# A change to a kernel

A Trainium2 kernel in raw Bass for eight cores. Each change is traced through the code before it is run; then its result is given, and at the end why.

## The inputs

From the reference program:

~~~python
D_MODEL = 1024
BATCH = 16
SEQ = 4096
DEPTH = 2
HEAD_DIM = 64
ATTN_WIDTH = D_MODEL // 2
N_Q_HEADS = ATTN_WIDTH // HEAD_DIM
N_KV_HEADS = max(N_Q_HEADS // 4, 1)
Q_PER_KV = N_Q_HEADS // N_KV_HEADS
KV_WIDTH = N_KV_HEADS * HEAD_DIM
WINDOW = 128
BLOCK = 128
CHUNK = 128
SGU_GROUP_DIM = 128
SGU_WIDTH = D_MODEL // 2
SGU_GROUPS = SGU_WIDTH // SGU_GROUP_DIM
ALPHA = (2.0 * DEPTH) ** 0.25
BETA = (8.0 * DEPTH) ** -0.25
LN_EPS = 1e-5
SPLITS = (ATTN_WIDTH, KV_WIDTH, KV_WIDTH, ATTN_WIDTH,
          SGU_WIDTH, SGU_WIDTH, SGU_WIDTH, D_MODEL, D_MODEL)
IN_COLS = sum(SPLITS)
kernel_name = "hybrid_swa_sink_sgu_gated_deepnorm"
def setup_inputs(seed: int = 0) -> dict:
    key = jax.random.key(seed)
    ks = jax.random.split(key, 16)
    L, D = DEPTH, D_MODEL
    x = jax.random.normal(ks[0], (BATCH, SEQ, D), jnp.float32)
    ln_in_g = 1.0 + 0.05 * jax.random.normal(ks[1], (D,), jnp.float32)
    ln_in_b = 0.02 * jax.random.normal(ks[2], (D,), jnp.float32)
    col_scale = jnp.concatenate([
        jnp.ones((ATTN_WIDTH + KV_WIDTH,), jnp.float32),
        jnp.full((KV_WIDTH,), BETA, jnp.float32),
        jnp.ones((ATTN_WIDTH,), jnp.float32),
        jnp.full((SGU_WIDTH,), BETA, jnp.float32),
        jnp.ones((2 * SGU_WIDTH + 2 * D,), jnp.float32)])
    w_in = jax.random.normal(ks[3], (L, D, IN_COLS), jnp.float32) * (D ** -0.5) * col_scale
    b_in = 0.02 * jax.random.normal(ks[4], (L, IN_COLS), jnp.float32)
    sinks = 0.5 * jax.random.normal(ks[5], (L, N_Q_HEADS), jnp.float32)
    vn_g = 1.0 + 0.05 * jax.random.normal(ks[6], (L, SGU_WIDTH), jnp.float32)
    vn_b = 0.02 * jax.random.normal(ks[7], (L, SGU_WIDTH), jnp.float32)
    w_s = jax.random.normal(ks[8], (L, SGU_GROUPS, CHUNK, CHUNK), jnp.float32) * (CHUNK ** -0.5)
    b_s = 1.0 + 0.1 * jax.random.normal(ks[9], (L, SGU_GROUPS, CHUNK), jnp.float32)
    p_a = jax.random.normal(ks[10], (L, ATTN_WIDTH, D), jnp.float32) * (ATTN_WIDTH ** -0.5) * BETA
    p_b = jax.random.normal(ks[11], (L, SGU_WIDTH, D), jnp.float32) * (SGU_WIDTH ** -0.5) * BETA
    w_out = jax.random.normal(ks[12], (L, D, D), jnp.float32) * (D ** -0.5) * BETA
    b_out = 0.02 * jax.random.normal(ks[13], (L, D), jnp.float32)
    ln_g = 1.0 + 0.05 * jax.random.normal(ks[14], (L, D), jnp.float32)
    ln_b = 0.02 * jax.random.normal(ks[15], (L, D), jnp.float32)
    return {"x": x, "ln_in_g": ln_in_g, "ln_in_b": ln_in_b, "w_in": w_in, "b_in": b_in,
            "sinks": sinks, "vn_g": vn_g, "vn_b": vn_b, "w_s": w_s, "b_s": b_s,
            "p_a": p_a, "p_b": p_b, "w_out": w_out, "b_out": b_out,
            "ln_g": ln_g, "ln_b": ln_b}
~~~

## The kernel

This version passes the check below. Parts that the changes do not touch are left out, as marked.

~~~python
import contextlib
import numpy as np
import concourse.bass as bass
import concourse.mybir as mybir
from concourse.bass_utils import run_bass_kernel_spmd
F32 = mybir.dt.float32
BF16 = mybir.dt.bfloat16
AF = mybir.ActivationFunctionType
ALU = mybir.AluOpType
D = 1024
ALPHA = 4.0 ** 0.25
EPS = 1e-5
BIG = 3.0e38
R_SLOTS = 4
N_CORES = 8
S_Q, S_KV, S_VB, S_U, S_GB, S_GA, S_RA, S_RB, S_PB, S_PA, S_WO = 0, 1, 2, 3, 4, 5, 6, 8, 10, 11, 12
N_SLAB = 14
B_Q, B_K, B_U, B_GB, B_GA, B_R, N_BIAS = 0, 4, 5, 9, 13, 17, 33
class _Op:
    __slots__ = ("eng", "fn", "reads", "writes", "chan", "deps", "signal", "ticket", "idx")
    def __init__(self, eng, fn, reads, writes, chan):
        self.eng, self.fn, self.reads, self.writes, self.chan = eng, fn, reads, writes, chan
        self.deps = []
        self.signal = False
        self.ticket = 0
class Prog:
    ENGS = ("pe", "act", "dve", "pool", "sp")
    def __init__(self):
        self.ops = []
        self.last_w = {}
        self.readers = {}
        self.chan_count = {}
        self.chan_batch = {}
    def add(self, eng, fn, reads=(), writes=(), chan=None, batch=False):
        op = _Op(eng, fn, tuple(reads), tuple(writes), chan)
        deps = set()
        for k in op.reads:
            w = self.last_w.get(k)
            if w is not None:
                deps.add(w)
        for k in op.writes:
            w = self.last_w.get(k)
            if w is not None:
                deps.add(w)
            for r in self.readers.get(k, ()):
                deps.add(r)
        deps.discard(op)
        op.deps = list(deps)
        for k in op.reads:
            self.readers.setdefault(k, []).append(op)
        for k in op.writes:
            self.last_w[k] = op
            self.readers[k] = []
        if chan is not None:
            self.chan_count[chan] = self.chan_count.get(chan, 0) + 1
            op.ticket = self.chan_count[chan]
            self.chan_batch[chan] = batch
        op.idx = len(self.ops)
        self.ops.append(op)
        return op
    def emit(self, nc, es):
# ... lines 62 to 72 left out
        esem = {e: es.enter_context(nc.semaphore("e_" + e)) for e in self.ENGS if cnt[e] > 0}
        csem = {c: es.enter_context(nc.semaphore("c_%d" % i)) for i, c in enumerate(self.chan_count)}
        def event(d):
            if d.chan is not None:
                n = self.chan_count[d.chan] if self.chan_batch[d.chan] else d.ticket
                return csem[d.chan], 16 * n
            return esem[d.eng], d.ticket
# ... lines 80 to 112 left out
        with nc.Block() as block:
            @block.tensor
            def _(e):
                run("pe", e)
            @block.scalar
            def _(e):
                run("act", e)
            @block.vector
            def _(e):
                run("dve", e)
            @block.gpsimd
            def _(e):
                run("pool", e)
            @block.sync
            def _(e):
                run("sp", e)
def build(n_tok, seq_len):
    assert n_tok % 1024 == 0 and seq_len % 512 == 0
    NT = n_tok // 512
    SEQT = seq_len // 512
    nc = bass.Bass("TRN2", target_bir_lowering=False)
    es = contextlib.ExitStack()
    P = Prog()
    def dram(name, shape, dt=F32, kind="ExternalInput"):
        return nc.dram_tensor(name, list(shape), dt, kind=kind).ap()
    x_d = dram("x", [n_tok, D])
    y_d = dram("y", [n_tok, D], kind="ExternalOutput")
    wpk = dram("wpk", [2, N_SLAB, 128, 4096])
    cst = dram("cst", [128, 2 * N_BIAS + 48 + 8])
    gbr = dram("gbr", [6, D])
    bout_d = dram("bout", [2, D])
    vbb_d = dram("vbb", [2, 512])
    vb_d = dram("vb", [2, 128])
    sinks_d = dram("sinks", [1, 2 * 2 * 4])
    wsT_d = dram("wsT", [2, 128, 512])
    vnb_d = dram("vnb", [2, 512])
    bs_d = dram("bs", [2, 512])
    ws = [dram("ws%d" % l, [N_SLAB, 128, 4096], BF16, kind="Internal") for l in range(2)]
    def sb(name, shape, dt=F32):
        return es.enter_context(nc.sbuf_tensor(name, list(shape), dt))
    ring = sb("ring", [128, R_SLOTS, 4096], BF16)
    xres = sb("xres", [128, 2, 4, D])
    stg = sb("stg", [128, 2, D])
    xbf = sb("xbf", [128, 4, D], BF16)
    xT = sb("xT", [128, 8, 512], BF16)
    qT = sb("qT", [128, 4, 4, 128], BF16)
    kpad = [sb("kpad%d" % l, [128, 2, 640], BF16) for l in range(2)]
    vcur = sb("vcur", [128, 4, 128], BF16)
    vprev = [sb("vprev%d" % l, [128, 5, 128], BF16) for l in range(2)]
    gaT = sb("gaT", [128, 4, 512], BF16)
    uT = sb("uT", [128, 4, 512], BF16)
    gbT = sb("gbT", [128, 4, 512], BF16)
    tRa = sb("tRa", [128, 8, 512], BF16)
    tRb = sb("tRb", [128, 8, 512], BF16)
    vbg = sb("vbg", [128, 4, 512])
    vnh = sb("vnh", [128, 4, 512], BF16)
    PT = sb("PT", [128, 8, 512], BF16)
    rec = sb("rec", [128, 512])
    t1 = sb("t1", [128, 512])
    mixed = sb("mixed", [128, 2, 512])
    gb = sb("gb", [128, 6, D])
    Cc = [sb("Cc%d" % l, [128, 4, 128]) for l in range(2)]
    mcur = sb("mcur", [128, 512], BF16)
    mprev = [sb("mprev%d" % l, [128, 2, 512], BF16) for l in range(2)]
    vbb = [sb("vbb%d" % l, [128, 512], BF16) for l in range(2)]
    vbc = [sb("vbc%d" % l, [128, 128]) for l in range(2)]
    wT_bf = [sb("wTbf%d" % l, [128, 4, 128], BF16) for l in range(2)]
    ident_bf = sb("ident_bf", [128, 128], BF16)
    ones_bf = sb("ones_bf", [128, 64], BF16)
    row0 = sb("row0", [128, 128], BF16)
    cs = sb("cs", [128, 2 * N_BIAS + 48 + 8])
    halfb = sb("halfb", [128, 2, 16])
    bigrow = sb("bigrow", [128, 1])
    rowmask = sb("rowmask", [128, 1])
    neghalf = sb("neghalf", [128, 2])
    sink_sb = sb("sink_sb", [1, 16])
    ones_f = sb("ones_f", [1, 128])
    st = sb("st", [128, 4, 12])
    mv = {k: sb("mv_" + k, [128, 4, 2]) for k in ("p", "i0", "i1", "v")}
    sm = {k: sb("sm_" + k, [128, 3, 4]) for k in ("p", "i0", "i1", "v")}
    def bfm(l, c):
        return cs[:, l * N_BIAS + c:l * N_BIAS + c + 1]
    def gTc(i, kc):
        o = 2 * N_BIAS + i * 8 + kc
        return cs[:, o:o + 1]
    def vng(l, g):
        o = 2 * N_BIAS + 48 + l * 4 + g
        return cs[:, o:o + 1]
    ps = [es.enter_context(nc.psum_tensor("ps%d" % i, [128, 512], F32)) for i in range(8)]
    psT = ps[7][:].bitcast(BF16)
    BD, BO = 5, 6
    POOLS = {"A": [0, 1], "S": [2, 3, 4, 7], "W": [0, 1, 2, 3, 4]}
    bank_ctr = {}
    def next_bank(pool):
        lst = POOLS[pool]
        c = bank_ctr.get(pool, 0)
        bank_ctr[pool] = c + 1
        return lst[c % len(lst)]
    def mm(out, lhsT, rhs, start, stop, reads, writes):
        P.add("pe", lambda e: e.matmul(out, lhsT, rhs, start=start, stop=stop), reads, writes)
    def act(out, in_, func, reads, writes, bias=None, scale=None):
        kw = {}
        if bias is not None:
            kw["bias"] = bias
        if scale is not None:
            kw["scale"] = scale
        P.add("act", lambda e: e.activation(out=out, in_=in_, func=func, **kw), reads, writes)
    def tt(eng, out, in0, in1, op, reads, writes):
        P.add(eng, lambda e: e.tensor_tensor(out=out, in0=in0, in1=in1, op=op), reads, writes)
    def ts(eng, out, in0, s1, op0, reads, writes, s2=None, op1=None):
        if op1 is None:
            P.add(eng, lambda e: e.tensor_scalar(out=out, in0=in0, scalar1=s1, scalar2=None, op0=op0), reads, writes)
        else:
            P.add(eng, lambda e: e.tensor_scalar(out=out, in0=in0, scalar1=s1, scalar2=s2, op0=op0, op1=op1),
                  reads, writes)
    def stt(out, in0, s, op0, in1, op1, reads, writes):
        P.add("dve", lambda e: e.scalar_tensor_tensor(out=out, in0=in0, scalar=s, in1=in1, op0=op0, op1=op1),
              reads, writes)
    def copy(eng, out, in_, reads, writes):
        P.add(eng, lambda e: e.tensor_copy(out=out, in_=in_), reads, writes)
    def memset(eng, ap, v, writes):
        P.add(eng, lambda e: e.memset(ap, v), (), writes)
    def dma(eng, out, in_, reads, writes, chan, batch=False):
        P.add(eng, lambda e: e.dma_start(out=out, in_=in_), reads, writes, chan=chan, batch=batch)
    def aff(ap, pattern, op, cm, key):
        P.add("pool", lambda e: e.affine_select(out=ap, in_=ap, pattern=pattern, compare_op=op, fill=0.0,
                                                 base=0, channel_multiplier=cm), (key,), (key,))
    for j in range(4):
        dma("sp", xres[:, 0, j, :], x_d[j * 128:(j + 1) * 128, :], (), (("xres", 0, j),), ("xr", 0, j))
    dma("sp", cs[:], cst, (), (("cs",),), "c_cs")
    dma("sp", gb[:, 0, :], gbr[0].partition_broadcast(128), (), (("gb", 0),), "c_g0")
    dma("sp", gb[:, 1, :], gbr[1].partition_broadcast(128), (), (("gb", 1),), "c_g0b")
    dma("sp", sink_sb[:], sinks_d, (), (("sink",),), "c_sk")
    for l in range(2):
        dma("sp", vbc[l][:], vb_d[l].partition_broadcast(128), (), (("vbc", l),), ("c_vbc", l))
    memset("dve", ident_bf[:], 1.0, (("ident",),))
    memset("dve", neghalf[:], -0.5, (("neghalf",),))
    aff(ident_bf[:], [[1, 128]], ALU.is_equal, -1, ("ident",))
    def cvt(l, s):
        n = 2048 if s == S_KV else 4096
        dma("pool", ws[l][s][:, 0:n], wpk[l, s][:, 0:n], (), (("cvt", l, s),), ("cvt", l, s), batch=True)
    for s in range(2):
        cvt(0, s)
    memset("dve", bigrow[:], 0.0, (("bigrow",),))
    memset("dve", bigrow[0:1, :], BIG, (("bigrow",),))
    memset("dve", rowmask[:], 1.0, (("rowmask",),))
    memset("dve", rowmask[0:1, :], 0.0, (("rowmask",),))
    memset("dve", ones_bf[:], 1.0, (("ones_bf",),))
    memset("dve", ones_f[:], 1.0, (("ones_f",),))
    memset("dve", row0[:], 0.0, (("row0",),))
    memset("dve", row0[0:1, :], 1.0, (("row0",),))
    for l in range(2):
        memset("dve", kpad[l][:], 0.0, (("kpad", l),))
        memset("dve", vbb[l][:], 0.0, (("vbb", l),))
    memset("dve", mcur[:], BIG, (("mcur",),))
    aff(mcur[:].rearrange("p (g t) -> p g t", g=4), [[0, 4], [1, 128]], ALU.is_ge, -1, ("mcur",))
    for l in range(2):
        memset("dve", mprev[l][:], BIG, (("mprev", l),))
        aff(mprev[l][:].rearrange("p h (g t) -> p (h g) t", g=4), [[0, 8], [-1, 128]], ALU.is_gt, 1, ("mprev", l))
    for s in range(2, N_SLAB):
        cvt(0, s)
    act(sink_sb[:], sink_sb[:], AF.Exp, (("sink",),), (("sink",),))
    for l in range(2):
        for h in range(8):
            hk, g = h // 4, h % 4
            ts("dve", mprev[l][0:1, hk, g * 128:(g + 1) * 128], ones_f[:],
               sink_sb[0:1, l * 8 + h:l * 8 + h + 1], ALU.mult, (("sink",), ("ones_f",)), (("mprev", l),))
        ts("dve", halfb[:, l, :], cs[:, l * N_BIAS + B_R:l * N_BIAS + B_R + 16], 0.5, ALU.mult,
           (("cs",),), (("halfb", l),))
    def setup_late():
        for i in range(2, 6):
            dma("sp", gb[:, i, :], gbr[i].partition_broadcast(128), (), (("gb", i),), ("c_g", i))
        for l in range(2):
            w = vbg[:, l, :]
            wk = ("vbg", l)
            vbk = ("vbg", 2 + l)
            dma("sp", w, wsT_d[l], (), (wk,), ("c_ws", l))
            dma("sp", vbg[:, 2 + l, :], vnb_d[l].partition_broadcast(128), (), (vbk,), ("c_vn", l))
            dma("sp", mixed[:, l, :], bs_d[l].partition_broadcast(128), (), (("mixed", l),), ("c_bs", l))
            dma("sp", t1[0:1, :] if l == 0 else rec[0:1, :], vbb_d[l:l + 1, :], (),
                (("t1",) if l == 0 else ("rec",),), ("c_vbb", l))
            aff(w.rearrange("p (g t) -> p g t", g=4), [[0, 4], [1, 128]], ALU.is_ge, -1, wk)
            copy("dve", wT_bf[l][:].rearrange("p g t -> p (g t)"), w, (wk,), (("wT", l),))
            b = BD if l == 0 else BO
            for g in range(4):
                mm(ps[b][:, g * 128:(g + 1) * 128], vbg[:, 2 + l, g * 128:(g + 1) * 128], w[:, g * 128:(g + 1) * 128],
                   True, True, (wk, vbk), (("ps", b),))
            tt("dve", Cc[l][:].rearrange("p g t -> p (g t)"), ps[b][:], mixed[:, l, :], ALU.add,
               (("ps", b), ("mixed", l)), (("Cc", l),))
            copy("dve", vbb[l][0:1, :], t1[0:1, :] if l == 0 else rec[0:1, :],
                 (("t1",) if l == 0 else ("rec",),), (("vbb", l),))
    def resid_bias(l):
        src = stg[:, l, :]
        dma("sp", src, bout_d[l].partition_broadcast(128), (), (("stg", l),), ("c_bo", l))
        i = 2 * l + 1
        stt(gb[:, i, :], src, 1.0 / ALPHA, ALU.mult, gb[:, i, :], ALU.add, (("stg", l), ("gb", i)), (("gb", i),))
    stages = []
    for i in range(NT // 2):
        stages += [(2 * i, 0), (2 * i + 1, 0), (2 * i, 1), (2 * i + 1, 1)]
    NS = len(stages)
    slab_seq = []
    for s, (t, l) in enumerate(stages):
        slab_seq += [(l, S_Q), (l, S_KV)]
        if s > 0:
            pl = stages[s - 1][1]
            slab_seq += [(pl, S_WO), (pl, S_WO + 1)]
        slab_seq += [(l, k) for k in (S_VB, S_U, S_GB, S_GA, S_RA, S_RA + 1, S_RB, S_RB + 1, S_PB, S_PA)]
    slab_seq += [(stages[-1][1], S_WO), (stages[-1][1], S_WO + 1)]
    wst = {"load": 0, "cur": 0}
    def issue_load():
        n = wst["load"]
        if n >= len(slab_seq):
            return
        wst["load"] = n + 1
        l, s = slab_seq[n]
        slot = n % R_SLOTS
        w = 2048 if s == S_KV else 4096
        dma("sp", ring[:, slot, 0:w], ws[l][s][:, 0:w], (("cvt", l, s),), (("ring", slot),), ("ring", slot))
    def acquire(l, s, ahead=0):
        n = wst["cur"] + ahead
        assert slab_seq[n] == (l, s), (slab_seq[n], l, s)
        return n % R_SLOTS
    def release(n=1):
        for _ in range(n):
            wst["cur"] += 1
            issue_load()
    def slab8(slot, w=512):
        return ring[:, slot, 0:8 * w].rearrange("p (k c) -> p k c", k=8)
    def slab4(slot):
        return ring[:, slot, :].rearrange("p (k c) -> p k c", k=4)
    def ln_stats(k, j, src, skey):
        P.add("dve", lambda e: e.bn_stats(out=st[:, j, 0:6], in_=src[:, 0:512]), (skey,), (("st", j),))
        P.add("dve", lambda e: e.bn_stats(out=st[:, j, 6:12], in_=src[:, 512:1024]), (skey,), (("st2", j),))
        P.add("dve", lambda e: e.bn_aggr(out=mv[k][:, j, :], in_=st[:, j, :]), (("st", j), ("st2", j)), (("mv", k, j),))
    def ln_rstd(k, j0, eps):
        js = (j0, j0 + 1)
        ts("dve", sm[k][:, 0, j0:j0 + 2], mv[k][:, j0:j0 + 2, 1], eps, ALU.add,
           tuple(("mv", k, j) for j in js), (("sm0", k, j0),))
        tt("pool", sm[k][:, 1, j0:j0 + 2], sm[k][:, 0, j0:j0 + 2], neghalf[:], ALU.pow,
           (("sm0", k, j0), ("neghalf",)), (("sm1", k, j0),))
    def ln_bias(k, j0):
        js = (j0, j0 + 1)
        stt(sm[k][:, 2, j0:j0 + 2], mv[k][:, j0:j0 + 2, 0], -1.0, ALU.mult, sm[k][:, 1, j0:j0 + 2], ALU.mult,
            tuple(("mv", k, j) for j in js) + (("sm1", k, j0),), (("sm2", k, j0),))
    def ln_apply(k, j, out, okey, src, skey):
        j0 = j & ~1
        act(out, src, AF.Identity, (skey, ("sm1", k, j0), ("sm2", k, j0)), (okey,),
            bias=sm[k][:, 2, j:j + 1], scale=sm[k][:, 1, j:j + 1])
    def ln_gb(buf, j, gi, after=None):
        d = xres[:, buf, j, :]
        key = ("xres", buf, j)
        tt("pool", d, d, gb[:, gi, :], ALU.mult, (key, ("gb", gi)), (key,))
        tt("pool", d, d, gb[:, gi + 1, :], ALU.add, (key, ("gb", gi + 1)), (key,))
        if after is not None:
            after()
    def transposes(kc2, gi):
        for h in range(2):
            kc = 2 * kc2 + h
            for j in range(4):
                o = psT[:, h * 512 + j * 128:h * 512 + (j + 1) * 128]
                i = xbf[:, j, kc * 128:(kc + 1) * 128]
                P.add("pe", (lambda o, i: lambda e: e.transpose(out=o, in_=i, identity=ident_bf[:]))(o, i),
                      (("xbf", j), ("ident",)), (("ps", 7),))
        for h in range(2):
            kc = 2 * kc2 + h
            act(xT[:, kc, :], psT[:, h * 512:(h + 1) * 512], AF.Identity, (("ps", 7), ("cs",)), (("xT", kc),),
                bias=gTc(gi + 1, kc), scale=gTc(gi, kc))
    XT = tuple(("xT", kc) for kc in range(8))
    def fm_tile(slot, col, pool, w=512):
        b = next_bank(pool)
        sl = slab8(slot, w)
        for kc in range(8):
            mm(ps[b][:], sl[:, kc, col * 128:(col + 1) * 128], xT[:, kc, :], kc == 0, kc == 7,
               (("ring", slot), ("xT", kc)), (("ps", b),))
        return b
    def region_qkv(s):
        t, l = stages[s]
        first = t % SEQT == 0
        slot = acquire(l, S_Q)
        for c in range(4):
            b = fm_tile(slot, c, "W")
            act(qT[:, :, c, :], ps[b][:].rearrange("p (j q) -> p j q", j=4), AF.Identity, (("ps", b), ("cs",)),
                (("qT", c),), bias=bfm(l, B_Q + c))
        release()
        slot = acquire(l, S_KV)
        if not first:
            copy("pool", kpad[l][:, :, 0:128], kpad[l][:, :, 512:640], (("kpad", l),), (("kpad", l),))
            copy("pool", vprev[l][:, 0, :], vprev[l][:, 4, :], (("vprev", l),), (("vprev", l),))
        b = fm_tile(slot, 0, "W", 256)
        for hk in range(2):
            r = slice(64 * hk, 64 * hk + 64)
            act(kpad[l][r, hk, 128:640], ps[b][r, :], AF.Identity, (("ps", b), ("cs",)), (("kpad", l),),
                bias=cs[r, l * N_BIAS + B_K:l * N_BIAS + B_K + 1])
        b = next_bank("W")
        sl = slab8(slot, 256)
        for j in range(4):
            for kc in range(8):
                mm(ps[b][:, j * 128:(j + 1) * 128], xT[:, kc, j * 128:(j + 1) * 128], sl[:, kc, 128:256],
                   kc == 0, kc == 7, (("ring", slot), ("xT", kc)), (("ps", b),))
        tt("dve", vcur[:], ps[b][:].rearrange("p (j d) -> p j d", j=4),
           vbc[l][:].unsqueeze(1).to_broadcast([128, 4, 128]), ALU.add, (("ps", b), ("vbc", l)), (("vcur",),))
        ts("dve", vprev[l][:, 1:5, :], vcur[:], rowmask[:, 0:1], ALU.mult, (("vcur",), ("rowmask",)),
           (("vprev", l),))
        release()
    def region_out(s, hooks):
        t, l = stages[s]
        buf = t % 2
        last = l == 1
        MT = tuple(("tRb", m) for m in range(8))
        so = [acquire(l, S_WO), acquire(l, S_WO + 1, 1)]
        gi = 2 * (l + 1)
        def second(j):
            if not last:
                ln_apply("p", j, xbf[:, j, :], ("xbf", j), xres[:, buf, j, :], ("xres", buf, j))
            ln_apply("p", j, xres[:, buf, j, :], ("xres", buf, j), xres[:, buf, j, :], ("xres", buf, j))
        def third(j):
            def out_dma():
                r0 = t * 512 + j * 128
                dma("sp", y_d[r0:r0 + 128, :], xres[:, buf, j, :], (("xres", buf, j),), (("y", t, j),),
                    ("yo", buf, j))
            ln_gb(buf, j, gi, out_dma if last else None)
        for j in range(4):
            for h in range(2):
                b = next_bank("W")
                sl = slab8(so[h])
                for kc in range(8):
                    mm(ps[b][:], tRb[:, kc, j * 128:(j + 1) * 128], sl[:, kc, :], kc == 0, kc == 7,
                       (("ring", so[h]),) + MT, (("ps", b),))
                z = xres[:, buf, j, h * 512:(h + 1) * 512]
                stt(z, z, 2.0 * ALPHA, ALU.mult, ps[b][:], ALU.add, (("xres", buf, j), ("ps", b)),
                    (("xres", buf, j),))
            ln_stats("p", j, xres[:, buf, j, :], ("xres", buf, j))
            if j % 2 == 1:
                ln_rstd("p", j - 1, 4.0 * EPS)
            if j == 3:
                ln_bias("p", 0)
                second(0)
                second(1)
        release(2)
        hooks.setdefault(("vb", 0), []).append(lambda: (ln_bias("p", 2), third(0)))
        hooks.setdefault(("vb", 1), []).append(lambda: second(2))
        hooks.setdefault(("vb", 2), []).append(lambda: (second(3), third(1)))
        hooks.setdefault(("u", 0), []).append(lambda: third(2))
        hooks.setdefault(("u", 2), []).append(lambda: third(3))
    def run_hooks(hooks, k):
        for f in hooks.get(k, ()):
            f()
# ... lines 460 to 462 left out
        def load(j):
            r0 = t1_ * 512 + j * 128
            dma("sp", stg[:, j % 2, :], x_d[r0:r0 + 128, :], (), (("stg", j % 2),), ("stg", j % 2))
        def stats(j0):
            for j in (j0, j0 + 1):
                ln_stats(k, j, stg[:, j % 2, :], ("stg", j % 2))
            ln_rstd(k, j0, EPS)
        def apply(j0):
            ln_bias(k, j0)
            for j in (j0, j0 + 1):
                ln_apply(k, j, xbf[:, j, :], ("xbf", j), stg[:, j % 2, :], ("stg", j % 2))
# ... lines 474 to 479 left out
    def resid_hooks(s, hooks):
        t, l = stages[s]
        buf, k = t % 2, "i%d" % (t % 2)
        def load(j):
            r0 = t * 512 + j * 128
            dma("sp", xres[:, buf, j, :], x_d[r0:r0 + 128, :], (), (("xres", buf, j),), ("xr", buf, j))
        def fin(j):
            d, key = xres[:, buf, j, :], ("xres", buf, j)
            ln_apply(k, j, d, key, d, key)
            ln_gb(buf, j, 0)
        for j in range(4):
            hooks.setdefault(("gb", j), []).append((lambda j: lambda: load(j))(j))
            hooks.setdefault(("r", 2 + 4 * j), []).append((lambda j: lambda: fin(j))(j))
    def region_mid(s, hooks):
# ... lines 494 to 496 left out
        def vb_norm(j0):
            for j in (j0, j0 + 1):
                ts("dve", vnh[:, j, :], vbg[:, j, :], mv["v"][:, j, 0:1], ALU.subtract,
                   (("vbg", j), ("mv", "v", j), ("sm1", "v", j0)), (("vnh", j),),
                   s2=sm["v"][:, 1, j:j + 1], op1=ALU.mult)
# ... lines 502 to 518 left out
            b = fm_tile(slot, c, "W")
# ... lines 520 to 526 left out
        def sgu(g):
            b = next_bank("S")
            for j in range(4):
                mm(ps[b][:, j * 128:(j + 1) * 128], vnh[:, j, g * 128:(g + 1) * 128], wT_bf[l][:, g, :], True, True,
                   (("vnh", j), ("wT", l)), (("ps", b),))
            mi = g % 2
            stt(mixed[:, mi, :].rearrange("p (j t) -> p j t", j=4), ps[b][:].rearrange("p (j t) -> p j t", j=4),
                vng(l, g), ALU.mult, Cc[l][:, g, :].unsqueeze(1).to_broadcast([128, 4, 128]), ALU.add,
                (("ps", b), ("cs",), ("Cc", l)), (("mixed", mi),))
        def ybm(g):
            tt("dve", gbT[:, g, :], mixed[:, g % 2, :], uT[:, g, :], ALU.mult, (("mixed", g % 2), ("uT", g)),
               (("gbT", g),))
        slot = acquire(l, S_GB)
        for c in range(4):
            b = fm_tile(slot, c, "W")
            act(gbT[:, c, :], ps[b][:], AF.Silu, (("ps", b), ("cs",)), (("gbT", c),), bias=bfm(l, B_GB + c))
            tt("pool", uT[:, c, :], uT[:, c, :], gbT[:, c, :], ALU.mult, (("uT", c), ("gbT", c)), (("uT", c),))
            run_hooks(hooks, ("gb", c))
        release()
        slot = acquire(l, S_GA)
        for c in range(4):
            b = fm_tile(slot, c, "W")
            act(gaT[:, c, :], ps[b][:], AF.Silu, (("ps", b), ("cs",)), (("gaT", c),), bias=bfm(l, B_GA + c))
            sgu(c)
            if c >= 1:
                ybm(c - 1)
            run_hooks(hooks, ("ga", c))
        ybm(3)
        release()
    def region_attn(s, hooks):
        t, l = stages[s]
        first = t % SEQT == 0
        def scores(j, hk):
            for kb in ((1,) if (first and j == 0) else (0, 1)):
                b = next_bank("S")
                mm(ps[b][:], kpad[l][:, hk, (j + kb) * 128:(j + kb + 1) * 128],
                   qT[:, j, :, :].rearrange("p c q -> p (c q)"), True, True,
                   (("kpad", l),) + tuple(("qT", c) for c in range(4)), (("ps", b),))
                pi = (j % 2) * 4 + hk * 2 + kb
                act(PT[:, pi, :], ps[b][:], AF.Exp, (("ps", b),), (("PT", pi),), scale=0.125)
                if kb == 0:
                    stt(PT[:, pi, :], PT[:, pi, :], bigrow[:, 0:1], ALU.max, mprev[l][:, hk, :], ALU.min,
                        (("PT", pi), ("bigrow",), ("mprev", l)), (("PT", pi),))
                else:
                    tt("dve", PT[:, pi, :], PT[:, pi, :], mcur[:], ALU.min, (("PT", pi), ("mcur",)), (("PT", pi),))
        def pv(j):
            no_prev = first and j == 0
            kbs = (1,) if no_prev else (0, 1)
            for kb in kbs:
                for hk in range(2):
                    pi = (j % 2) * 4 + hk * 2 + kb
                    mm(ps[BD][64 * hk:64 * hk + 64, :], ones_bf[:], PT[:, pi, :], kb == kbs[0],
                       kb == 1 and not no_prev, (("PT", pi), ("ones_bf",)), (("ps", BD),))
            if no_prev:
                for hk in range(2):
                    mm(ps[BD][64 * hk:64 * hk + 64, :], ones_bf[0:1, :], mprev[l][0:1, hk, :], False, True,
                       (("mprev", l), ("ones_bf",)), (("ps", BD),))
            for kb in kbs:
                for hk in range(2):
                    pi = (j % 2) * 4 + hk * 2 + kb
                    v = vprev[l][:, j, :] if kb == 0 else vcur[:, j, :]
                    mm(ps[BO][64 * hk:64 * hk + 64, :], v[:, 64 * hk:64 * hk + 64], PT[:, pi, :], kb == kbs[0],
                       kb == 1, (("PT", pi), ("vprev", l) if kb == 0 else ("vcur",)), (("ps", BO),))
            P.add("dve", lambda e: e.reciprocal(out=rec[:], in_=ps[BD][:]), (("ps", BD),), (("rec",),))
            tt("dve", t1[:], ps[BO][:], rec[:], ALU.mult, (("ps", BO), ("rec",)), (("t1",),))
            ga = gaT[:, :, j * 128:(j + 1) * 128]
            GK = tuple(("gaT", c) for c in range(4))
            tt("dve", ga, t1[:].rearrange("p (c q) -> p c q", c=4), ga, ALU.mult, (("t1",),) + GK, GK)
        events = {}
        for j in range(4):
            events.setdefault(4 * j - 1, []).append((lambda j: lambda: scores(j, 0))(j))
            events.setdefault(4 * j, []).append((lambda j: lambda: scores(j, 1))(j))
            events.setdefault(4 * j + 2, []).append((lambda j: lambda: pv(j))(j))
        for f in events.get(-1, ()):
            f()
        for i in range(16):
            if i % 4 == 0:
                slot = acquire(l, S_RA + i // 4)
            b = fm_tile(slot, i % 4, "A")
            dst, dk = (tRa, "tRa") if i < 8 else (tRb, "tRb")
            act(dst[:, i % 8, :], ps[b][:], AF.Tanh, (("ps", b), ("halfb", l)), ((dk, i % 8),),
                bias=halfb[:, l, i:i + 1], scale=0.5)
            for f in events.get(i, ()):
                f()
            run_hooks(hooks, ("r", i))
            if i % 4 == 3:
                release()
    def region_merge(s):
        t, l = stages[s]
        gi = None
        if s + 1 < NS:
            gi = 2 * stages[s + 1][1]
        for which, src, dst, key in ((S_PB, gbT, tRb, "tRb"), (S_PA, gaT, tRa, "tRa")):
            slot = acquire(l, which)
            sl = slab4(slot)
            skey = "gbT" if which == S_PB else "gaT"
            for m in range(8):
                b = next_bank("W")
                for kc in range(4):
                    mm(ps[b][:], sl[:, kc, m * 128:(m + 1) * 128], src[:, kc, :], kc == 0, kc == 3,
                       (("ring", slot), (skey, kc)), (("ps", b),))
                stt(dst[:, m, :], dst[:, m, :], 1.0, ALU.add, ps[b][:], ALU.mult, ((key, m), ("ps", b)), ((key, m),))
                if which == S_PA:
                    tt("pool", tRb[:, m, :], tRa[:, m, :], tRb[:, m, :], ALU.add, (("tRa", m), ("tRb", m)),
                       (("tRb", m),))
                elif m % 2 == 1 and gi is not None:
                    transposes(m // 2, gi)
            release()
# ... lines 635 to 645 left out
    resid_bias(0)
    resid_bias(1) if False else None
    setup_late()
    for j in range(4):
# ... lines 650 to 654 left out
    for s in range(NS):
        hooks = {}
        region_qkv(s)
        if s > 0:
            region_out(s - 1, hooks)
        if s + 1 < NS and stages[s + 1][1] == 0:
            lnin_hooks(s, hooks)
        if stages[s][1] == 0 and s > 0:
            resid_hooks(s, hooks)
        region_mid(s, hooks)
        region_attn(s, hooks)
        region_merge(s)
    hooks = {}
    region_out(NS - 1, hooks)
    for k in (("vb", 0), ("vb", 1), ("vb", 2), ("u", 0), ("u", 2)):
        run_hooks(hooks, k)
    P.emit(nc, es)
    es.close()
    return nc
_CACHE = {}
def _get_nc(n_tok, seq_len):
    key = (n_tok, seq_len)
    if key not in _CACHE:
        _CACHE[key] = build(n_tok, seq_len)
    return _CACHE[key]
_HEADS = np.array([(p // 64 * 4 + c) * 64 + p % 64 for c in range(4) for p in range(128)])
def _slab(cols):
    n = cols.shape[1]
    return cols.reshape(8, 128, n).transpose(1, 0, 2).reshape(128, 8 * n)
def _pack_layer(w_in, p_a, p_b, w_out):
    kv = _slab(w_in[:, 512:768])
    out = [_slab(w_in[:, 0:512][:, _HEADS]), np.concatenate([kv, np.zeros_like(kv)], axis=1),
           _slab(w_in[:, 1792:2304]), _slab(w_in[:, 1280:1792]), _slab(w_in[:, 2304:2816]),
           _slab(w_in[:, 768:1280][:, _HEADS])]
    out += [_slab(w_in[:, 2816 + i * 512:2816 + (i + 1) * 512]) for i in range(4)]
    out.append(p_b.reshape(4, 128, D).transpose(1, 0, 2).reshape(128, 4 * D))
    out.append(p_a[_HEADS].reshape(4, 128, D).transpose(1, 0, 2).reshape(128, 4 * D))
    out += [_slab(w_out[:, i * 512:(i + 1) * 512]) for i in range(2)]
    return np.stack(out)
def _fm(v):
    return v.reshape(-1, 128).T
def _bias_layer(b):
    return np.concatenate([_fm(b[0:512][_HEADS]), _fm(b[512:640]), _fm(b[1280:1792]), _fm(b[2304:2816]),
                           _fm(b[768:1280][_HEADS]), _fm(b[2816:4864])], axis=1)
def _run(x, p, n_cores=N_CORES):
    B, S, _ = x.shape
# ... lines 701 to 705 left out
    cst = np.concatenate([_bias_layer(p["b_in"][0]), _bias_layer(p["b_in"][1])] + [_fm(r) for r in rows]
                         + [_fm(p["vn_g"][0]), _fm(p["vn_g"][1])], axis=1)
    shared = {
        "wpk": f(np.stack([_pack_layer(p["w_in"][l], p["p_a"][l], p["p_b"][l], p["w_out"][l]) for l in range(2)])),
        "cst": f(cst), "gbr": f(np.stack(rows)), "bout": p["b_out"],
        "vbb": f(p["b_in"][:, 1792:2304]), "vb": f(p["b_in"][:, 640:768]),
        "sinks": p["sinks"].reshape(1, 16),
        "wsT": f(p["w_s"].transpose(0, 3, 1, 2).reshape(2, 128, 512)),
        "vnb": p["vn_b"], "bs": p["b_s"].reshape(2, 512),
    }
    xf = f(x).reshape(n_cores, n_tok, D)
    in_maps = [dict(shared, x=xf[c]) for c in range(n_cores)]
    res = run_bass_kernel_spmd(nc, in_maps, core_ids=list(range(n_cores)))
    out = np.stack([np.asarray(r["y"]) for r in res.results], axis=0)
    return out.reshape(B, S, D).astype(np.float32)
def kernel(x, ln_in_g, ln_in_b, w_in, b_in, sinks, vn_g, vn_b, w_s, b_s, p_a, p_b, w_out, b_out, ln_g, ln_b):
    params = dict(ln_in_g=ln_in_g, ln_in_b=ln_in_b, w_in=w_in, b_in=b_in, sinks=sinks, vn_g=vn_g, vn_b=vn_b,
                  w_s=w_s, b_s=b_s, p_a=p_a, p_b=p_b, w_out=w_out, b_out=b_out, ln_g=ln_g, ln_b=ln_b)
    return _run(np.asarray(x), params)
~~~

## The check

Each version is built for the chip and then run in the instruction-level simulator with its race detector on. The run must end, and the outputs must be finite and agree with the reference within bounds. A version can fail by a data race, a semaphore race, a deadlock, NaN or inf, wrong values, a read of memory that it has not written, or a refusal by the build. The simulator fills memory that was never written with NaN and refuses most reads of bytes that still belong to an earlier tile. The race detector takes semaphore waits and drains, with what follows from them, as order. Queue order serves between TensorE's matmuls and transposes, except in the row-tile case below; on another engine it does not order a compute instruction's write after an earlier compute instruction's read, whatever the distance. It also counts as data races, when nothing orders them, two engines on one PSUM bank and 32-partition quadrant, reads included; two matmuls from different row tiles of one tiling mode into one bank and quadrant; and two Pool instructions in which different Q7 cores both read or both write the same 16 partitions, the cores being counted from each operand's start partition. A wait on an engine's compute instruction covers its earlier compute instructions. Most reads of SBUF or PSUM bytes last written under another tensor's name are refused, padding included.

## Change 1, to the kernel above

~~~diff
--- before.py
+++ after.py
@@ -10,7 +10,7 @@
 D = 1024
 ALPHA = 4.0 ** 0.25
 EPS = 1e-5
-BIG = 3.0e38
+NEG = -3.0e38
 R_SLOTS = 4
 N_CORES = 8
 S_Q, S_KV, S_VB, S_U, S_GB, S_GA, S_RA, S_RB, S_PB, S_PA, S_WO = 0, 1, 2, 3, 4, 5, 6, 8, 10, 11, 12
@@ -143,7 +143,7 @@
     bout_d = dram("bout", [2, D])
     vbb_d = dram("vbb", [2, 512])
     vb_d = dram("vb", [2, 128])
-    sinks_d = dram("sinks", [1, 2 * 2 * 4])
+    sinks_d = dram("sinks", [16])
     wsT_d = dram("wsT", [2, 128, 512])
     vnb_d = dram("vnb", [2, 512])
     bs_d = dram("bs", [2, 512])
@@ -157,8 +157,7 @@
     xT = sb("xT", [128, 8, 512], BF16)
     qT = sb("qT", [128, 4, 4, 128], BF16)
     kpad = [sb("kpad%d" % l, [128, 2, 640], BF16) for l in range(2)]
-    vcur = sb("vcur", [128, 4, 128], BF16)
-    vprev = [sb("vprev%d" % l, [128, 5, 128], BF16) for l in range(2)]
+    vbuf = [sb("vbuf%d" % l, [128, 5, 128], BF16) for l in range(2)]
     gaT = sb("gaT", [128, 4, 512], BF16)
     uT = sb("uT", [128, 4, 512], BF16)
     gbT = sb("gbT", [128, 4, 512], BF16)
@@ -166,27 +165,26 @@
     tRb = sb("tRb", [128, 8, 512], BF16)
     vbg = sb("vbg", [128, 4, 512])
     vnh = sb("vnh", [128, 4, 512], BF16)
+    Pq = sb("Pq", [128, 2, 8, 256], BF16)
     PT = sb("PT", [128, 8, 512], BF16)
-    rec = sb("rec", [128, 512])
-    t1 = sb("t1", [128, 512])
+    nmx = sb("nmx", [128, 2, 8])
+    den = sb("den", [128, 2, 8])
+    esk = sb("esk", [128, 2, 8])
+    rcp = sb("rcp", [128, 2, 8])
     mixed = sb("mixed", [128, 2, 512])
     gb = sb("gb", [128, 6, D])
     Cc = [sb("Cc%d" % l, [128, 4, 128]) for l in range(2)]
-    mcur = sb("mcur", [128, 512], BF16)
-    mprev = [sb("mprev%d" % l, [128, 2, 512], BF16) for l in range(2)]
+    band = sb("band", [128, 2, 256], BF16)
     vbb = [sb("vbb%d" % l, [128, 512], BF16) for l in range(2)]
     vbc = [sb("vbc%d" % l, [128, 128]) for l in range(2)]
     wT_bf = [sb("wTbf%d" % l, [128, 4, 128], BF16) for l in range(2)]
     ident_bf = sb("ident_bf", [128, 128], BF16)
-    ones_bf = sb("ones_bf", [128, 64], BF16)
     row0 = sb("row0", [128, 128], BF16)
     cs = sb("cs", [128, 2 * N_BIAS + 48 + 8])
     halfb = sb("halfb", [128, 2, 16])
-    bigrow = sb("bigrow", [128, 1])
-    rowmask = sb("rowmask", [128, 1])
     neghalf = sb("neghalf", [128, 2])
-    sink_sb = sb("sink_sb", [1, 16])
-    ones_f = sb("ones_f", [1, 128])
+    sink_sb = sb("sink_sb", [128, 16])
+    nsink = sb("nsink", [128, 16])
     st = sb("st", [128, 4, 12])
     mv = {k: sb("mv_" + k, [128, 4, 2]) for k in ("p", "i0", "i1", "v")}
     sm = {k: sb("sm_" + k, [128, 3, 4]) for k in ("p", "i0", "i1", "v")}
@@ -201,7 +199,7 @@
     ps = [es.enter_context(nc.psum_tensor("ps%d" % i, [128, 512], F32)) for i in range(8)]
     psT = ps[7][:].bitcast(BF16)
     BD, BO = 5, 6
-    POOLS = {"A": [0, 1], "S": [2, 3, 4, 7], "W": [0, 1, 2, 3, 4]}
+    POOLS = {"A": [0, 1], "S": [2, 3, 4], "T": [5, 7], "W": [0, 1, 2, 3, 4]}
     bank_ctr = {}
     def next_bank(pool):
         lst = POOLS[pool]
@@ -242,7 +240,7 @@
     dma("sp", cs[:], cst, (), (("cs",),), "c_cs")
     dma("sp", gb[:, 0, :], gbr[0].partition_broadcast(128), (), (("gb", 0),), "c_g0")
     dma("sp", gb[:, 1, :], gbr[1].partition_broadcast(128), (), (("gb", 1),), "c_g0b")
-    dma("sp", sink_sb[:], sinks_d, (), (("sink",),), "c_sk")
+    dma("sp", sink_sb[:], sinks_d.partition_broadcast(128), (), (("sink",),), "c_sk")
     for l in range(2):
         dma("sp", vbc[l][:], vb_d[l].partition_broadcast(128), (), (("vbc", l),), ("c_vbc", l))
     memset("dve", ident_bf[:], 1.0, (("ident",),))
@@ -253,32 +251,27 @@
         dma("pool", ws[l][s][:, 0:n], wpk[l, s][:, 0:n], (), (("cvt", l, s),), ("cvt", l, s), batch=True)
     for s in range(2):
         cvt(0, s)
-    memset("dve", bigrow[:], 0.0, (("bigrow",),))
-    memset("dve", bigrow[0:1, :], BIG, (("bigrow",),))
-    memset("dve", rowmask[:], 1.0, (("rowmask",),))
-    memset("dve", rowmask[0:1, :], 0.0, (("rowmask",),))
-    memset("dve", ones_bf[:], 1.0, (("ones_bf",),))
-    memset("dve", ones_f[:], 1.0, (("ones_f",),))
     memset("dve", row0[:], 0.0, (("row0",),))
     memset("dve", row0[0:1, :], 1.0, (("row0",),))
     for l in range(2):
         memset("dve", kpad[l][:], 0.0, (("kpad", l),))
         memset("dve", vbb[l][:], 0.0, (("vbb", l),))
-    memset("dve", mcur[:], BIG, (("mcur",),))
-    aff(mcur[:].rearrange("p (g t) -> p g t", g=4), [[0, 4], [1, 128]], ALU.is_ge, -1, ("mcur",))
-    for l in range(2):
-        memset("dve", mprev[l][:], BIG, (("mprev", l),))
-        aff(mprev[l][:].rearrange("p h (g t) -> p (h g) t", g=4), [[0, 8], [-1, 128]], ALU.is_gt, 1, ("mprev", l))
+    memset("dve", band[:], 0.0, (("band",),))
+    memset("dve", band[:, 1, 0:128], NEG, (("band",),))
+    for i in range(2):
+        P.add("pool", (lambda i: lambda e: e.affine_select(
+            out=band[:, i, 128:256], in_=band[:, i, 128:256], pattern=[[-1, 128]], compare_op=ALU.is_ge, fill=NEG,
+            base=0, channel_multiplier=1))(i), (("band",),), (("band",),))
+    P.add("pool", lambda e: e.affine_select(
+        out=band[:, 0, 0:128], in_=band[:, 0, 0:128], pattern=[[1, 128]], compare_op=ALU.is_gt, fill=NEG,
+        base=0, channel_multiplier=-1), (("band",),), (("band",),))
     for s in range(2, N_SLAB):
         cvt(0, s)
-    act(sink_sb[:], sink_sb[:], AF.Exp, (("sink",),), (("sink",),))
+    ts("dve", nsink[:], sink_sb[:], -1.0, ALU.mult, (("sink",),), (("nsink",),))
     for l in range(2):
-        for h in range(8):
-            hk, g = h // 4, h % 4
-            ts("dve", mprev[l][0:1, hk, g * 128:(g + 1) * 128], ones_f[:],
-               sink_sb[0:1, l * 8 + h:l * 8 + h + 1], ALU.mult, (("sink",), ("ones_f",)), (("mprev", l),))
         ts("dve", halfb[:, l, :], cs[:, l * N_BIAS + B_R:l * N_BIAS + B_R + 16], 0.5, ALU.mult,
            (("cs",),), (("halfb", l),))
+    mixed1 = [Pq[0:1, l, :, :].rearrange("p h k -> p (h k)")[:, 0:1024].bitcast(F32) for l in range(2)]
     def setup_late():
         for i in range(2, 6):
             dma("sp", gb[:, i, :], gbr[i].partition_broadcast(128), (), (("gb", i),), ("c_g", i))
@@ -289,8 +282,8 @@
             dma("sp", w, wsT_d[l], (), (wk,), ("c_ws", l))
             dma("sp", vbg[:, 2 + l, :], vnb_d[l].partition_broadcast(128), (), (vbk,), ("c_vn", l))
             dma("sp", mixed[:, l, :], bs_d[l].partition_broadcast(128), (), (("mixed", l),), ("c_bs", l))
-            dma("sp", t1[0:1, :] if l == 0 else rec[0:1, :], vbb_d[l:l + 1, :], (),
-                (("t1",) if l == 0 else ("rec",),), ("c_vbb", l))
+            dma("sp", mixed1[l], vbb_d[l:l + 1, :], (),
+                (("Pq", l),), ("c_vbb", l))
             aff(w.rearrange("p (g t) -> p g t", g=4), [[0, 4], [1, 128]], ALU.is_ge, -1, wk)
             copy("dve", wT_bf[l][:].rearrange("p g t -> p (g t)"), w, (wk,), (("wT", l),))
             b = BD if l == 0 else BO
@@ -299,8 +292,8 @@
                    True, True, (wk, vbk), (("ps", b),))
             tt("dve", Cc[l][:].rearrange("p g t -> p (g t)"), ps[b][:], mixed[:, l, :], ALU.add,
                (("ps", b), ("mixed", l)), (("Cc", l),))
-            copy("dve", vbb[l][0:1, :], t1[0:1, :] if l == 0 else rec[0:1, :],
-                 (("t1",) if l == 0 else ("rec",),), (("vbb", l),))
+            copy("dve", vbb[l][0:1, :], mixed1[l],
+                 (("Pq", l),), (("vbb", l),))
     def resid_bias(l):
         src = stg[:, l, :]
         dma("sp", src, bout_d[l].partition_broadcast(128), (), (("stg", l),), ("c_bo", l))
@@ -397,7 +390,7 @@
         slot = acquire(l, S_KV)
         if not first:
             copy("pool", kpad[l][:, :, 0:128], kpad[l][:, :, 512:640], (("kpad", l),), (("kpad", l),))
-            copy("pool", vprev[l][:, 0, :], vprev[l][:, 4, :], (("vprev", l),), (("vprev", l),))
+            copy("pool", vbuf[l][:, 0, :], vbuf[l][:, 4, :], (("vbuf", l),), (("vbuf", l),))
         b = fm_tile(slot, 0, "W", 256)
         for hk in range(2):
             r = slice(64 * hk, 64 * hk + 64)
@@ -409,10 +402,8 @@
             for kc in range(8):
                 mm(ps[b][:, j * 128:(j + 1) * 128], xT[:, kc, j * 128:(j + 1) * 128], sl[:, kc, 128:256],
                    kc == 0, kc == 7, (("ring", slot), ("xT", kc)), (("ps", b),))
-        tt("dve", vcur[:], ps[b][:].rearrange("p (j d) -> p j d", j=4),
-           vbc[l][:].unsqueeze(1).to_broadcast([128, 4, 128]), ALU.add, (("ps", b), ("vbc", l)), (("vcur",),))
-        ts("dve", vprev[l][:, 1:5, :], vcur[:], rowmask[:, 0:1], ALU.mult, (("vcur",), ("rowmask",)),
-           (("vprev", l),))
+        tt("dve", vbuf[l][:, 1:5, :], ps[b][:].rearrange("p (j d) -> p j d", j=4),
+           vbc[l][:].unsqueeze(1).to_broadcast([128, 4, 128]), ALU.add, (("ps", b), ("vbc", l)), (("vbuf", l),))
         release()
     def region_out(s, hooks):
         t, l = stages[s]
@@ -556,47 +547,68 @@
     def region_attn(s, hooks):
         t, l = stages[s]
         first = t % SEQT == 0
-        def scores(j, hk):
-            for kb in ((1,) if (first and j == 0) else (0, 1)):
+        bd = [band[:, 1 if (first and j == 0) else 0, :] for j in range(4)]
+        def scores(j, cs_):
+            q = j % 2
+            for c in cs_:
                 b = next_bank("S")
-                mm(ps[b][:], kpad[l][:, hk, (j + kb) * 128:(j + kb + 1) * 128],
-                   qT[:, j, :, :].rearrange("p c q -> p (c q)"), True, True,
-                   (("kpad", l),) + tuple(("qT", c) for c in range(4)), (("ps", b),))
-                pi = (j % 2) * 4 + hk * 2 + kb
-                act(PT[:, pi, :], ps[b][:], AF.Exp, (("ps", b),), (("PT", pi),), scale=0.125)
-                if kb == 0:
-                    stt(PT[:, pi, :], PT[:, pi, :], bigrow[:, 0:1], ALU.max, mprev[l][:, hk, :], ALU.min,
-                        (("PT", pi), ("bigrow",), ("mprev", l)), (("PT", pi),))
-                else:
-                    tt("dve", PT[:, pi, :], PT[:, pi, :], mcur[:], ALU.min, (("PT", pi), ("mcur",)), (("PT", pi),))
+                mm(ps[b][:], qT[:, j, c, :], kpad[l][:, :, j * 128:(j + 2) * 128], True, True,
+                   (("kpad", l), ("qT", c)), (("ps", b),))
+                for hk in range(2):
+                    h = 2 * c + hk
+                    o = ps[b][:, hk * 256:(hk + 1) * 256]
+                    si = l * 8 + h
+                    P.add("dve", (lambda o, h, si, m: lambda e: e.tensor_tensor_reduce(
+                        out=o, in0=o, in1=m, scale=-0.125, scalar=nsink[:, si:si + 1], op0=ALU.add, op1=ALU.min,
+                        accum_out=nmx[:, q, h:h + 1]))(o, h, si, bd[j]), (("ps", b), ("band",), ("nsink",)),
+                        (("ps", b), ("nmx", q, c)))
+                for hk in range(2):
+                    h = 2 * c + hk
+                    o = ps[b][:, hk * 256:(hk + 1) * 256]
+                    P.add("act", (lambda o, h: lambda e: e.activation(
+                        out=Pq[:, q, h, :], in_=o, func=AF.Exp, scale=-1.0, bias=nmx[:, q, h:h + 1],
+                        accum_out=den[:, q, h:h + 1]))(o, h), (("ps", b), ("nmx", q, c)),
+                        (("Pq", q), ("den", q)))
+        def norm(j):
+            q = j % 2
+            tt("dve", esk[:, q, :], nmx[:, q, :], sink_sb[:, l * 8:l * 8 + 8], ALU.add,
+               tuple(("nmx", q, c) for c in range(4)) + (("sink",),), (("esk", q),))
+            act(esk[:, q, :], esk[:, q, :], AF.Exp, (("esk", q),), (("esk", q),))
+            tt("dve", den[:, q, :], den[:, q, :], esk[:, q, :], ALU.add, (("den", q), ("esk", q)), (("den", q),))
+            P.add("dve", lambda e: e.reciprocal(out=rcp[:, q, :], in_=den[:, q, :]), (("den", q),), (("rcp", q),))
+            for h in range(8):
+                ts("dve", Pq[:, q, h, :], Pq[:, q, h, :], rcp[:, q, h:h + 1], ALU.mult, (("Pq", q), ("rcp", q)),
+                   (("Pq", q),))
+        def turn(j):
+            q = j % 2
+            for hk in range(2):
+                b = next_bank("T")
+                pt = ps[b][:].bitcast(BF16)
+                for kb in range(2):
+                    for c in range(4):
+                        o = pt[:, (kb * 4 + c) * 128:(kb * 4 + c + 1) * 128]
+                        i = Pq[:, q, 2 * c + hk, kb * 128:(kb + 1) * 128]
+                        P.add("pe", (lambda o, i: lambda e: e.transpose(out=o, in_=i, identity=ident_bf[:]))(o, i),
+                              (("Pq", q), ("ident",)), (("ps", b),))
+                pi = q * 4 + hk * 2
+                copy("dve", PT[:, pi:pi + 2, :], pt.rearrange("p (a k) -> p a k", a=2), (("ps", b),),
+                     (("PT", pi), ("PT", pi + 1)))
         def pv(j):
-            no_prev = first and j == 0
-            kbs = (1,) if no_prev else (0, 1)
-            for kb in kbs:
+            for kb in range(2):
                 for hk in range(2):
                     pi = (j % 2) * 4 + hk * 2 + kb
-                    mm(ps[BD][64 * hk:64 * hk + 64, :], ones_bf[:], PT[:, pi, :], kb == kbs[0],
-                       kb == 1 and not no_prev, (("PT", pi), ("ones_bf",)), (("ps", BD),))
-            if no_prev:
-                for hk in range(2):
-                    mm(ps[BD][64 * hk:64 * hk + 64, :], ones_bf[0:1, :], mprev[l][0:1, hk, :], False, True,
-                       (("mprev", l), ("ones_bf",)), (("ps", BD),))
-            for kb in kbs:
-                for hk in range(2):
-                    pi = (j % 2) * 4 + hk * 2 + kb
-                    v = vprev[l][:, j, :] if kb == 0 else vcur[:, j, :]
-                    mm(ps[BO][64 * hk:64 * hk + 64, :], v[:, 64 * hk:64 * hk + 64], PT[:, pi, :], kb == kbs[0],
-                       kb == 1, (("PT", pi), ("vprev", l) if kb == 0 else ("vcur",)), (("ps", BO),))
-            P.add("dve", lambda e: e.reciprocal(out=rec[:], in_=ps[BD][:]), (("ps", BD),), (("rec",),))
-            tt("dve", t1[:], ps[BO][:], rec[:], ALU.mult, (("ps", BO), ("rec",)), (("t1",),))
+                    mm(ps[BO][64 * hk:64 * hk + 64, :], vbuf[l][:, j + kb, 64 * hk:64 * hk + 64], PT[:, pi, :], kb == 0,
+                       kb == 1, (("PT", pi), ("vbuf", l)), (("ps", BO),))
             ga = gaT[:, :, j * 128:(j + 1) * 128]
             GK = tuple(("gaT", c) for c in range(4))
-            tt("dve", ga, t1[:].rearrange("p (c q) -> p c q", c=4), ga, ALU.mult, (("t1",),) + GK, GK)
+            tt("dve", ga, ps[BO][:].rearrange("p (c q) -> p c q", c=4), ga, ALU.mult, (("ps", BO),) + GK, GK)
         events = {}
         for j in range(4):
-            events.setdefault(4 * j - 1, []).append((lambda j: lambda: scores(j, 0))(j))
-            events.setdefault(4 * j, []).append((lambda j: lambda: scores(j, 1))(j))
-            events.setdefault(4 * j + 2, []).append((lambda j: lambda: pv(j))(j))
+            events.setdefault(4 * j - 1, []).append((lambda j: lambda: scores(j, (0, 1)))(j))
+            events.setdefault(4 * j, []).append((lambda j: lambda: scores(j, (2, 3)))(j))
+            events.setdefault(4 * j + 1, []).append((lambda j: lambda: norm(j))(j))
+            events.setdefault(4 * j + 3, []).insert(0, (lambda j: lambda: turn(j))(j))
+            events.setdefault(4 * j + 4, []).insert(0, (lambda j: lambda: pv(j))(j))
         for f in events.get(-1, ()):
             f()
         for i in range(16):
@@ -611,7 +623,8 @@
             run_hooks(hooks, ("r", i))
             if i % 4 == 3:
                 release()
-    def region_merge(s):
+        return events[16]
+    def region_merge(s, tail):
         t, l = stages[s]
         gi = None
         if s + 1 < NS:
@@ -622,6 +635,9 @@
             skey = "gbT" if which == S_PB else "gaT"
             for m in range(8):
                 b = next_bank("W")
+                if which == S_PB and m == 1:
+                    for f in tail:
+                        f()
                 for kc in range(4):
                     mm(ps[b][:], sl[:, kc, m * 128:(m + 1) * 128], src[:, kc, :], kc == 0, kc == 3,
                        (("ring", slot), (skey, kc)), (("ps", b),))
@@ -662,14 +678,15 @@
         if stages[s][1] == 0 and s > 0:
             resid_hooks(s, hooks)
         region_mid(s, hooks)
-        region_attn(s, hooks)
-        region_merge(s)
+        tail = region_attn(s, hooks)
+        region_merge(s, tail)
     hooks = {}
     region_out(NS - 1, hooks)
     for k in (("vb", 0), ("vb", 1), ("vb", 2), ("u", 0), ("u", 2)):
         run_hooks(hooks, k)
     P.emit(nc, es)
     es.close()
+    mybir.codegen_inst_isa_subclasses(nc)
     return nc
 _CACHE = {}
 def _get_nc(n_tok, seq_len):
@@ -709,7 +726,7 @@
         "wpk": f(np.stack([_pack_layer(p["w_in"][l], p["p_a"][l], p["p_b"][l], p["w_out"][l]) for l in range(2)])),
         "cst": f(cst), "gbr": f(np.stack(rows)), "bout": p["b_out"],
         "vbb": f(p["b_in"][:, 1792:2304]), "vb": f(p["b_in"][:, 640:768]),
-        "sinks": p["sinks"].reshape(1, 16),
+        "sinks": f(p["sinks"].reshape(2, 2, 4).transpose(0, 2, 1).reshape(16)),
         "wsT": f(p["w_s"].transpose(0, 3, 1, 2).reshape(2, 128, 512)),
         "vnb": p["vn_b"], "bs": p["b_s"].reshape(2, 512),
     }
~~~

### Trace

1. The diff, hunk by hunk.
   - `BIG` becomes `NEG = -3.0e38`.
   - `sinks_d` becomes `[16]`.
   - `vcur` and `vprev` become `vbuf[l]` `[128, 5, 128]`.
   - `rec`, `t1`, `mcur`, `mprev`, `ones_bf`, `bigrow`, `rowmask` and `ones_f` go. `Pq`, `nmx`, `den`, `esk`, `rcp`, `band` and `nsink` come.
   - Bank pools become S = 2,3,4 and T = 5,7.
   - Sinks are broadcast to 128 partitions, and masks are built in `band`.
   - `mixed1`, a view of `Pq`, stages the `vbb` rows.
   - `region_qkv` writes V into `vbuf` slots 1 to 4 and carries slot 4 to slot 0.
   - `region_attn` now puts queries on partitions: scores, norm, turn, pv.
   - `pv(3)` moves into `region_merge` as `tail`.
   - A codegen call is added, and the host reorders the sinks.

2. Space. Removed bytes per partition: `rec` and `t1` 4096, `mcur` 1024, `mprev` 4096, `vcur` 1024, plus small ones. Added: `Pq` 2*8*256*2 = 8192, `band` 1024, plus some hundreds of bytes. The total falls.

3. Is head order kept? Row `l*8 + 2*c + hk` must hold the sink of head `hk*4 + c`. The host does `reshape(2, 2, 4).transpose(0, 2, 1)`, which turns (l, hk, c) into (l, c, hk). The indices agree.

4. Masks. `band[:, i, 128:256]` keeps p - k >= 0, which is causal. `band[:, 0, 0:128]` keeps k - p > 0, the same window as the old mask on transposed axes. `band[:, 1, 0:128]` is NEG. -3e38 fits bf16, and multiplied by -0.125 it gives 3.75e37, still finite. For (score + band) times the scale, the minimum is -max, and the scalar `nsink` joins the sink. The exponential of -3.75e37 plus a small value is exactly 0. A fully masked previous block therefore yields weights of zero, not NaN.

5. Operands of the reduction. `in0` and `out` are fp32 in PSUM, and `in1` is bf16 in SBUF. VectorE may take one tensor input from PSUM and must write 4-byte elements there, as the Trainium skill says of PSUM; both hold. The instruction's own build is served by the new `mybir.codegen_inst_isa_subclasses(nc)`; its insides are not printed.

6. Could ScalarE read a score bank while VectorE works on it? Both reductions of a `c` are added before both activations, and each writes `("ps", b)`. The first activation depends on the last writer, the second reduction. The next matmul into bank 2, 3 or 4 writes `("ps", b)` and depends on both activations as readers. Engine pairs on one bank are kept apart by that key.

7. Banks 5 and 7 in `turn`. Each tensor-wide `copy` reads `("ps", b)`, and the next transposes write it. `transposes` in the merge uses `("ps", 7)` too, so bank 7 is shared by key. Bank 6 is written by `pv` and read by the `ga` product under `("ps", BO)`. No unordered pair appears. Eight transposes fill 8*128*2 = 2048 bytes, one bank.

8. Event order. For j = 0: scores at -1 and 0, norm at 1, turn at 3, pv at 4. For j = 1: scores at 3 and 4, inserted behind turn(0) and pv(0). For j = 3: turn at 15, pv at 16, which `return events[16]` hands to the merge. The merge runs it at S_PB, m = 1, before the S_PA loop reads `gaT`. `PT` and `Pq` alternate on j % 2, with keys on both halves. The order holds.

9. `mixed1`: 1024 bf16 columns bitcast to 512 fp32 on partition 0, written by a DMA under `("Pq", l)` and read by the copy to `vbb`. The first `Pq` activation writes the same key and so depends on that copy. This closes.

10. Who writes `vbuf[l][:, 0, :]` before its first read? The name is new, so unchanged omitted lines cannot write it. The printed writers are two:
    - `copy("pool", vbuf[l][:, 0, :], vbuf[l][:, 4, :], ...)`, under `if not first`;
    - `tt("dve", vbuf[l][:, 1:5, :], ...)`, slots 1 to 4.

    The setup loop memsets `kpad[l]` and `vbb[l]`, not `vbuf[l]`. Stage 0 is (t, l) = (0, 0), and `first = t % SEQT == 0` is true, so the copy is skipped. Slot 0 is unwritten when attention begins.

11. Is slot 0 read in that stage? The old `pv` used `kbs = (1,)` for `first and j == 0`. The new one runs `for kb in range(2)` always. For j = 0, kb = 0 the matmul takes `vbuf[l][:, j + kb, 64 * hk:64 * hk + 64]`, which is slot 0, as stationary operand, with `PT[:, 0, :]` for hk = 0. The same happens for hk = 1 with `PT[:, 2, :]`.

12. Do the zero weights protect it? `PT[:, 0, :]` is exactly 0 by step 4. Slot 0 holds the fill value NaN, and 0 times NaN is NaN, summed over 128 keys into `ps[BO]`. The kb = 1 matmul accumulates onto it with `start` false. The product with `gaT` then carries NaN into `gaT[:, :, 0:128]`, on through S_PA into `tRb`, and through `region_out` into tokens 0 to 127. The K side has no such hole: `kpad` is memset whole, so its unread columns are zeros. Layer 1 repeats the fault with `vbuf[1]` at stage (0, 1).

13. Later tiles. For t = 1, not first, slot 4 is written and copied into slot 0, so the read is sound. At the start of a second sequence slot 0 holds finite values of the previous one, and zero weights cancel them. Only the first tile of each layer is affected.

14. Weighing. No race, bank clash or space fault was found, and the reduction instruction is the only build risk. The read of `vbuf[0][:, 0, :]` at stage 0 is certain on every schedule, since no instruction ever writes those bytes before it. The cause is an unwritten operand. Its effect under a NaN fill is NaN in `ps[BO]` and the outputs, because masking by zero weights does not remove NaN. The forecast is failure with NaN, with a report as an unwritten read as the nearest alternative.

Verdict before the run: it produces NaN or inf (chance of passing: 4 in 100).

### Result

The version read memory that it had not written, or went out of bounds.

~~~text
RuntimeError: Attempt to read data for sbuf tensor vbuf0 (id: 14) accessed memory that's uninitialized
~~~

## Trying a fix

Steps 10 and 11 found it: `vbuf0` is `vbuf[0]`, whose slot 0 `pv(0)` reads in stage 0. A repair can give slot 0 of both layers finite bytes before attention; a setup memset does so and keeps the uniform kb loop.

~~~diff
--- before.py
+++ after.py
@@ -257,4 +257,5 @@
         memset("dve", kpad[l][:], 0.0, (("kpad", l),))
         memset("dve", vbb[l][:], 0.0, (("vbb", l),))
+        memset("dve", vbuf[l][:, 0, :], 0.0, (("vbuf", l),))
     memset("dve", band[:], 0.0, (("band",),))
     memset("dve", band[:, 1, 0:128], NEG, (("band",),))
~~~

Slot 0 holds zeros before `pv(0)`, and slots 1 to 4 are written in `region_qkv`, so every operand slice of `vbuf` is initialised. Zero weights times zeros add nothing. The memset shares the `("vbuf", l)` key, so later writers and the matmuls follow it; it takes no space. The main risk is a fault hidden behind the first read, in the reduction, its accumulator output or the transposes, none of which the message has tested to the end. Chance of passing: 84 in 100.

The patched version passed the check.

The pass confirms that zeros in slot 0 of both `vbuf` tensors are enough for the check; the patched version was not run on a chip. The patch cures the fault: the matmuls now read defined bytes, and their masked weights add nothing. It gives up nothing of the change. The memset is not the only repair: skipping kb = 0 in `pv` when `first and j == 0`, with `start` then true at kb = 1, would also avoid the read, at the price of the uniform loop.

## Why change 1 failed

The rule is the check's: a matmul's read of SBUF bytes that nothing has written is refused, whatever weights they would be multiplied by. Before the change, `kbs = (1,) if no_prev else (0, 1)` kept `pv` from reading slot 0 of `vprev` at the start of a sequence.

On a chip (not run) the code gives 0 times leftover bytes: harmless if they decode as finite bf16, NaN if as NaN or inf.

The trace in hindsight. The cause was right, the way of failing was not: the run stopped at the read, before any NaN could spread. Steps 10 and 11 decided it, with the skipped copy, slots 1 to 4 written, and `kb` starting at 0.

Step 14 misjudged the outcome: "The forecast is failure with NaN"; the report was the unwritten read which that step ranked second. The NaN chain of step 12 was therefore not reached in the simulator. Its words "its unread columns are zeros" are also wrong: `scores` reads columns 0 to 127 of `kpad` at j = 0, and in stage 0 they are zeros because only the memset has written them.

The build question about the reduction instruction in step 5, which rested on unprinted insides, is settled: the run began, and the patched version passes with that instruction unchanged.

To carry over. When a change replaces a skipped block by a masked one with zero weights, check that every operand of the block now read has been written before the first trip; under this check a matmul's unwritten read is refused before its NaN can count.
